# A change to a kernel

A Trainium2 kernel in Tile. Each change is traced through the code before it is run; then its result is given, and at the end why.

## The inputs

From the reference program:

~~~python
D_MODEL = 1024
BATCH = 1
SEQ = 256
DEPTH = 2
N_MIXERS = 2
A_CONFIGS = ((128, 1), (512, 4), (2048, 16))
A_GROUPS = len(A_CONFIGS)
A_HEADS = 16
A_HEAD_DIM = D_MODEL // A_HEADS
A_WIDTH = A_HEADS * A_HEAD_DIM
N_BUCKETS = 32
MAX_DISTANCE = 2048
B_HEADS = 4
B_DK = D_MODEL // 2 // B_HEADS
B_DV = D_MODEL // B_HEADS
B_QK = B_HEADS * B_DK
B_V = B_HEADS * B_DV
B_GATE_RANK = 16
B_TAU = 16.0
B_CHUNK = 64
B_IN = 2 * B_QK + B_V + B_GATE_RANK + B_V
D_FF = 2816
CONV_W = 3
EPS = 1e-6
NEG_INF = -1e30
N_A = (DEPTH + 1) // 2
N_B = DEPTH // 2
kernel_name = "hybrid_dilated_gla_convffn"
_drawn_inputs = setup_inputs
def setup_inputs(seed: int = 0) -> dict:
    key = jax.random.key(seed)
    ks = jax.random.split(key, 24)
    f32 = jnp.float32
    nrm = lambda k, shape, s: jax.random.normal(k, shape, f32) * s
    D = D_MODEL
    return {
        "x": nrm(ks[0], (BATCH, SEQ, D), 1.0),
        "c": nrm(ks[1], (BATCH, D), 1.0),
        "w_in_a": nrm(ks[2], (N_A, D, A_GROUPS * 3 * A_WIDTH), D ** -0.5),
        "w_out_a": nrm(ks[3], (N_A, A_WIDTH, D), A_WIDTH ** -0.5),
        "rel_bias": nrm(ks[4], (N_BUCKETS, A_GROUPS * A_HEADS), 0.5),
        "w_in_b": nrm(ks[5], (N_B, D, B_IN), D ** -0.5),
        "w_gate_b": nrm(ks[6], (N_B, B_GATE_RANK, B_QK), B_GATE_RANK ** -0.5),
        "b_gate_b": nrm(ks[7], (N_B, B_QK), 0.1),
        "gnorm_b": 1.0 + nrm(ks[8], (N_B, B_DV), 0.02),
        "w_out_b": nrm(ks[9], (N_B, B_V, D), B_V ** -0.5),
        "norm_mix": 1.0 + nrm(ks[10], (DEPTH, D), 0.02),
        "norm_ffn": 1.0 + nrm(ks[11], (DEPTH, D), 0.02),
        "w_ada": nrm(ks[12], (DEPTH, D, 6 * D), 0.5 * D ** -0.5),
        "b_ada": nrm(ks[13], (DEPTH, 6 * D), 0.02),
        "w_up": nrm(ks[14], (DEPTH, D, 2 * D_FF), D ** -0.5),
        "conv_w": nrm(ks[15], (DEPTH, CONV_W, 2 * D_FF), CONV_W ** -0.5),
        "conv_b": nrm(ks[16], (DEPTH, 2 * D_FF), 0.02),
        "w_down": nrm(ks[17], (DEPTH, D_FF, D), D_FF ** -0.5),
        "norm_final": 1.0 + nrm(ks[18], (D,), 0.02),
    }
def setup_inputs(seed=0):
    import zlib
    import numpy as np
    out = dict(_drawn_inputs(seed))
    spreads = {}
    factors = {'b_gate_b': 6.001,
     'gnorm_b': 8.0,
     'norm_mix': 6.756,
     'norm_ffn': 6.659,
     'conv_b': 6.834,
     'norm_final': 2.894}
    for name, (base, spread) in spreads.items():
        noise = np.random.default_rng([zlib.crc32(name.encode()), seed]).standard_normal(out[name].shape)
        drawn = base * np.exp(spread * noise) if base else spread * noise
        out[name] = __import__('jax').numpy.asarray(drawn.astype(out[name].dtype))
    for name, factor in factors.items():
        out[name] = (out[name] * factor).astype(out[name].dtype)
    return out
~~~

## The kernel

This version passes the check below.

~~~python
import math
from contextlib import ExitStack
import numpy as np
import concourse.bass as bass
import concourse.tile as tile
from concourse import mybir
from concourse.masks import make_identity
from concourse._compat import with_exitstack
F32 = mybir.dt.float32
EXP_LN = "natural_log_exp_and_others"
F32R = mybir.dt.float32r
U32 = mybir.dt.uint32
AF = mybir.ActivationFunctionType
ALU = mybir.AluOpType
P = 128
D = 1024
T = 256
KT = D // P
E = 64
NPAIR = 8
NG = 3
FF = 2816
NFF = FF // P
NH_B = 4
CH = 64
EPS = 1e-6
NEG = -1e30
CONFIGS = ((128, 1), (512, 4), (2048, 16))
N_BUCKETS = 32
MAX_DISTANCE = 2048
ROWS = ((0, 512), (2, 256), (1, 256))
NROW = 1024
BCOLS = 2 * P + T + 1
C_BADA = 0
C_NMIX = C_BADA + 96
C_NFFN = C_NMIX + 16
C_NFIN = C_NFFN + 16
C_CW = C_NFIN + 8
C_CB = C_CW + 2 * 3 * 44
C_BG = C_CB + 2 * 44
C_GN = C_BG + 4
C_END = C_GN + 2
ADA_ORDER = [x for kt in range(KT) for x in ((0, kt), (1, kt))]
ADA_ORDER += [(2, kt) for kt in range(KT)]
ADA_ORDER += [x for kt in range(KT) for x in ((3, kt), (4, kt))]
ADA_ORDER += [(5, kt) for kt in range(KT)]
@with_exitstack
def trunk(ctx: ExitStack, tc: tile.TileContext, I, out):
    nc = tc.nc
    PSUM = bass.MemoryType.PSUM
    const = ctx.enter_context(tc.tile_pool(name="const", bufs=1))
    state = ctx.enter_context(tc.tile_pool(name="state", bufs=1))
    wraw = ctx.enter_context(tc.tile_pool(name="wraw", bufs=4))
    wspl = ctx.enter_context(tc.tile_pool(name="wspl", bufs=3))
    tmp = ctx.enter_context(tc.tile_pool(name="tmp", bufs=3))
    psum = ctx.enter_context(tc.tile_pool(name="psum", bufs=2, space=PSUM))
    dram = ctx.enter_context(tc.tile_pool(name="dram", bufs=1, space=bass.MemoryType.DRAM))
    cycle = iter("pstpstst" * 1000)
    def bank(name="ps", tag=None):
        tag = tag or next(cycle)
        return psum.tile([P, 512], F32, tag=tag, name=name, bufs={"p": 2, "s": 3, "t": 3}[tag])
    mm = nc.tensor.matmul
    def exp_ln_after(last):
        with tc.issue_after(last.ins):
            nc.scalar.preload_act_table_set(EXP_LN)
    c_row = wspl.tile([P, 2048], F32, tag="whi", name="c_row")
    nc.sync.dma_start(c_row[:1, :D], I["c"])
    x_all = state.tile([P, KT, T], F32, name="x_all")
    x = [x_all[:, kt, :] for kt in range(KT)]
    for i in range(2):
        nc.sync.dma_start(x_all[:, 4 * i : 4 * i + 4, :], I["xT"][:, 4 * i : 4 * i + 4, :])
    small = const.tile([P, C_END], F32, name="small")
    nc.sync.dma_start(small, I["small"])
    def col(at):
        return small[:, at : at + 1]
    ones_row = const.tile([1, P], F32, name="ones_row")
    nc.vector.memset(ones_row, 1.0)
    ones_d = const.tile([P, P], F32, name="ones_d")
    nc.vector.memset(ones_d, 1.0 / D)
    ones_v = const.tile([P, P], F32, name="ones_v")
    nc.vector.memset(ones_v, 1.0 / 256)
    eps = const.tile([P, 1], F32, name="eps")
    nc.vector.memset(eps, EPS)
    ident = const.tile([P, P], F32, name="ident")
    make_identity(nc, ident)
    c_bc = const.tile([P, D], F32, name="c_bc")
    for n in range(2):
        ps = bank("cb", "t")
        mm(ps, ones_row, c_row[:1, 512 * n : 512 * n + 512], start=True, stop=True)
        silu = nc.scalar.activation(c_bc[:, 512 * n : 512 * n + 512], ps, AF.Silu)
    exp_ln_after(silu)
    mod = {}
    def ada_chunk(l, n, engines="vv"):
        raw = wraw.tile([P, 2048], F32, tag="raw", name="ada_raw")
        nc.sync.dma_start(raw, I["w_ada"][l, n])
        for s in range(2):
            piece, kt = ADA_ORDER[2 * n + s]
            dot = tmp.tile([P, 1], F32, tag="dot", name="dot", bufs=4)
            w = raw[:, D * s : D * s + D]
            if engines[s] == "v":
                nc.vector.tensor_tensor_reduce(
                    w, w, c_bc, op0=ALU.mult, op1=ALU.add, scale=1.0, scalar=0.0, accum_out=dot,
                )
            else:
                nc.gpsimd.tensor_tensor(w, w, c_bc, op=ALU.mult)
                nc.scalar.activation(w, w, AF.Identity, accum_out=dot)
            m = state.tile([P, 1], F32, tag=f"mod{l}{piece}{kt}", name="mod")
            b = col(C_BADA + 48 * l + 8 * piece + kt)
            if piece in (1, 4):
                g = col((C_NMIX if piece == 1 else C_NFFN) + 8 * l + kt)
                sc = tmp.tile([P, 1], F32, tag="sc", name="sc", bufs=4)
                nc.vector.tensor_scalar(sc, dot, b, 1.0, op0=ALU.add, op1=ALU.add)
                nc.vector.tensor_tensor(m, sc, g, op=ALU.mult)
            else:
                nc.vector.tensor_tensor(m, dot, b, op=ALU.add)
            mod[l, piece, kt] = m
    def split(src, n, pool=True):
        raw = wraw.tile([P, 2048], F32, tag="raw", name="raw")
        nc.sync.dma_start(raw[:, :n], src)
        hi = wspl.tile([P, 2048], F32R, tag="whi", name="whi")
        lo = wspl.tile([P, 2048], F32R, tag="wlo", name="wlo")
        for i in range(0, n, n // 2):
            c = slice(i, i + n // 2)
            nc.scalar.copy(hi[:, c], raw[:, c])
        cuts = [0, n // 2, n] if not pool else [0, 3 * n // 8, 3 * n // 4, n]
        for i, (a, b) in enumerate(zip(cuts, cuts[1:])):
            eng = nc.gpsimd if i == 2 else nc.vector
            eng.tensor_tensor(lo[:, a:b], raw[:, a:b], hi[:, a:b].bitcast(F32), op=ALU.subtract)
        return hi, lo
    def mm3(ps, a, b, start, stop):
        mm(ps, a[0], b[0], start=start, stop=False)
        mm(ps, a[0], b[1], start=False, stop=False)
        mm(ps, a[1], b[0], start=False, stop=stop)
    def hpart(name, dt, n=KT):
        return [state.tile([P, T], dt, tag=f"{name}{k}", name=name) for k in range(n)]
    def rstd_of(squares, ones, tag=None):
        ps = bank("ms", tag)
        for i, sq in enumerate(squares):
            mm(ps[:, :T], ones, sq, start=(i == 0), stop=(i == len(squares) - 1))
        ln = tmp.tile([P, T], F32, tag="ln", name="ln", bufs=2)
        nc.scalar.activation(ln, ps[:, :T], AF.Ln, bias=eps[:, 0:1])
        r = tmp.tile([P, T], F32, tag="rstd", name="rstd", bufs=2)
        nc.scalar.activation(r, ln, AF.Exp, scale=-0.5)
        return r
    sums = {}
    def add_square(kt):
        sq = tmp.tile([P, T], F32, tag="sq", name="sq")
        nc.scalar.activation(sq, x[kt], AF.Square)
        if kt in (0, KT - 1):
            sums[kt > 0] = sq
        else:
            acc = tmp.tile([P, T], F32, tag="sqacc", name="sqacc")
            nc.vector.tensor_tensor(acc, sums[0], sq, op=ALU.add)
            sums[0] = acc
    h_hi, h_lo = hpart("hhi", F32R), hpart("hlo", F32R)
    def by_residue(ap):
        return ap.rearrange("p (i r) -> p r i", r=2)
    def in_order(ap):
        return ap.rearrange("p (r i) -> p i r", r=2)
    def grouped(ap):
        return ap.rearrange("p (r i) -> p r i", r=2)
    def normed(l, sub, squares=None):
        r = rstd_of(squares or [sums[0], sums[1]], ones_d)
        for kt in range(KT):
            xr = tmp.tile([P, T], F32, tag="xr", name="xr")
            a, sh = mod[l, 3 * sub + 1, kt], mod[l, 3 * sub, kt]
            nc.vector.scalar_tensor_tensor(xr, x[kt], a[:, 0:1], r, op0=ALU.mult, op1=ALU.mult)
            src, hi, lo = xr[:, :], h_hi[kt][:, :], h_lo[kt][:, :]
            if (l, sub) == (0, 0):
                src, hi, lo = by_residue(src), grouped(hi), grouped(lo)
            nc.scalar.activation(hi, src, AF.Identity, bias=sh[:, 0:1])
            nc.vector.scalar_tensor_tensor(
                lo, src, sh[:, 0:1], hi.bitcast(F32), op0=ALU.add, op1=ALU.subtract
            )
        return [(h_hi[kt], h_lo[kt]) for kt in range(KT)]
    def residual(l, sub, kt, ps):
        g = mod[l, 3 * sub + 2, kt]
        nc.vector.scalar_tensor_tensor(x[kt], ps, g[:, 0:1], x[kt], op0=ALU.mult, op1=ALU.add)
    def parts(w, at, n=P):
        return w[0][:, at : at + n], w[1][:, at : at + n]
    tab = const.tile([33, 48], F32, name="tab")
    nc.sync.dma_start(tab[:32, :], I["rel_bias"])
    nc.vector.memset(tab[32:33, :], 1.0)
    oh = wspl.tile([P, 2048], F32, tag="whi", name="oh")
    nc.sync.dma_start(oh[:33, :NROW], I["onehot"])
    rows = wspl.tile([P, 2048], F32, tag="wlo", name="rows")
    at = 0
    for g, n in ROWS:
        ps = bank("rows", "s")
        c = slice(at, at + n)
        mm(ps[:16, :n], tab[:, 16 * g : 16 * g + 16], oh[:33, c], start=True, stop=True)
        nc.vector.tensor_copy(rows[:16, c], ps[:16, :n])
        at += n
    rows_d = dram.tile([16, NROW], F32, name="rows_d")
    nc.sync.dma_start(rows_d, rows[:16, :NROW])
    at_pool = tc.tile_pool(name="att", bufs=2)
    att = at_pool.__enter__()
    def load_bias(u):
        b = att.tile([P, 2, BCOLS], F32, tag="bias", name="bias")
        r = rows_d[:, :]
        for hh in range(2):
            at = r.offset + (2 * u + hh) * NROW
            src = bass.AP(r.tensor, at, [[2, P], [1, T + 1]])
            nc.sync.dma_start(b[:, hh, 2 * P :], src)
            src = bass.AP(r.tensor, at + 512, [[1, P], [256, 2], [1, P]])
            nc.sync.dma_start(b[:, hh, 0 : 2 * P].rearrange("p (g x) -> p g x", g=2), src)
        return b
    squares = []
    for kt in range(KT):
        sq = att.tile([P, T], F32, tag=f"ohi{kt}", name="sq", bufs=1)
        if kt % 2:
            nc.vector.tensor_tensor(sq, x[kt], x[kt], op=ALU.mult)
        else:
            nc.scalar.activation(sq, x[kt], AF.Square)
        squares.append(sq)
    w0 = []
    for kt in range(KT):
        ada_chunk(0, kt, "pv")
        w0.append(split(I["w0"][kt], 15 * P, pool=False))
    h = normed(0, 0, squares=squares)
    o_hi, o_lo = [], []
    rest = [(0, n) for n in range(8, 24)] + [(1, n) for n in range(24)]
    def next_ada():
        if rest:
            ada_chunk(*rest.pop(0))
    def attend(u, q, k, v, bias):
        p_t = []
        for hh in range(2):
            e = slice(E * hh, E * hh + E)
            p = att.tile([P, 2, 512], F32, tag="prob", name="prob")
            m = tmp.tile([P, 8], F32, tag="m", name="m")
            b = bias[:, hh, :]
            for n in range(2):
                s = bank("s", "s")
                mm(s[:, 0:T], q[0][e, P * n : P * n + P], k[0][e, :], start=True, stop=True)
                for g in (1, 2):
                    c = slice(P * n, P * n + P)
                    mm(s[:, P * g + P : P * g + 2 * P], q[g][e, c], k[g][e, c], start=True, stop=True)
                first = BCOLS - 2 + n
                back = bass.AP(b.tensor, b.offset + first, [b.ap[0], [T - 1 - first, 2], [-1, T]])
                nc.vector.tensor_tensor_reduce(
                    p[:, n, :].rearrange("p (a b) -> p a b", a=2), s.rearrange("p (a b) -> p a b", a=2), back,
                    op0=ALU.add, op1=ALU.max, scale=1.0, scalar=-3e38, accum_out=m[:, n : n + 1],
                )
            nc.vector.tensor_scalar(m[:, 2:4], m[:, 0:2], -1.0, None, op0=ALU.mult)
            for n in range(2):
                nc.scalar.activation(p[:, n, :], p[:, n, :], AF.Exp, bias=m[:, 2 + n : 3 + n],
                                     accum_out=m[:, 4 + n : 5 + n])
            nc.vector.reciprocal(m[:, 6:8], m[:, 4:6])
            dg = att.tile([P, 2, P], F32, tag="dg", name="dg")
            for n in range(2):
                nc.vector.tensor_scalar(dg[:, n, :], ident, m[:, 6 + n : 7 + n], None, op0=ALU.mult)
            pt = att.tile([P, 2, 512], F32, tag="pt", name="pt")
            for n in range(2):
                t = bank("t", "t")
                for j in range(2):
                    keys = by_residue(p[:, j, 0:T])[:, n, :]
                    mm(t[:, P * j : P * j + P], keys, dg[:, j, :], start=True, stop=True)
                for g in (1, 2):
                    mm(t[:, P * g + P : P * g + 2 * P], p[:, n, P * g + P : P * g + 2 * P], dg[:, n, :],
                       start=True, stop=True)
                (nc.vector.tensor_copy if n else nc.scalar.copy)(pt[:, n, :], t)
            p_t.append(pt)
        po = bank("po", "t")
        for n in range(2):
            for hh in range(2):
                mm(po[E * hh : E * hh + E, :T], v[n][:, E * hh : E * hh + E], p_t[hh][:, n, 0:T],
                   start=(n == 0), stop=False)
        for n in range(2):
            for g in (1, 2):
                for hh in range(2):
                    mm(po[E * hh : E * hh + E, P * n : P * n + P],
                       v[n][:, P * g + E * hh : P * g + E * hh + E],
                       p_t[hh][:, n, P * g + P : P * g + 2 * P], start=False, stop=(n == 1 and g == 2))
        hi = att.tile([P, T], F32R, tag=f"ohi{u}", name="ohi", bufs=1)
        lo = att.tile([P, T], F32R, tag=f"olo{u}", name="olo", bufs=1)
        src, hv, lv = in_order(po[:, :T]), *(z.rearrange("p (i r) -> p i r", r=2) for z in (hi, lo))
        nc.scalar.copy(hv, src)
        nc.vector.tensor_tensor(lv, src, hv.bitcast(F32), op=ALU.subtract)
        o_hi.append(hi)
        o_lo.append(lo)
    def evacuate(q, k, g, pq, pk):
        nc.scalar.mul(q[g], pq, 0.125)
        if g == 0:
            nc.vector.tensor_copy(k[g].rearrange("p (i r) -> p i r", r=2), in_order(pk))
        else:
            nc.vector.tensor_copy(k[g], pk)
    for u in range(NPAIR):
        bias = load_bias(u)
        q = [att.tile([P, T], F32, tag=f"q{g}", name="q") for g in range(NG)]
        k = [att.tile([P, T], F32, tag=f"k{g}", name="k") for g in range(NG)]
        v = [att.tile([P, NG * P], F32, tag=f"v{t}", name="v") for t in range(2)]
        if u == 0:
            b0 = [bank("pqk", tg) for tg in "ssspp"]
            pqk = [b[:, T * i : T * i + T] for b in b0[:3] for i in range(2)]
            pv = b0[3:]
            b1 = [bank("pqk", "t") for _ in range(3)]
            pqk1 = [b[:, T * i : T * i + T] for b in b1 for i in range(2)]
            for kt in range(KT):
                s, e = kt == 0, kt == KT - 1
                for i in range(2 * NG):
                    mm3(pqk[i][:, :T], parts(w0[kt], P * i), h[kt], s and i % 2 == 0, e and i % 2 == 1)
                wv = parts(w0[kt], 6 * P, NG * P)
                for t in range(2):
                    ht = [y[:, P * t : P * t + P] for y in h[kt]]
                    mm3(pv[t][:, : NG * P], ht, wv, s, e)
                for i in range(2 * NG):
                    mm3(pqk1[i], parts(w0[kt], 9 * P + P * i), h[kt], s and i % 2 == 0, e and i % 2 == 1)
        if u < 2:
            for g in range(NG):
                evacuate(q, k, g, (pqk, pqk1)[u][2 * g], (pqk, pqk1)[u][2 * g + 1])
        else:
            for g in range(NG):
                w = split(I["wqk"][u - 2, g], 2048)
                pqk = bank("pqk", "p")
                pq, pk = pqk[:, :T], pqk[:, T:]
                for kt in range(KT):
                    s, e = kt == 0, kt == KT - 1
                    mm3(pq[:, :T], parts(w, 2 * P * kt), h[kt], s, False)
                    mm3(pk[:, :T], parts(w, 2 * P * kt + P), h[kt], False, e)
                evacuate(q, k, g, pq, pk)
        if u > 0:
            pv = [bank("pv", "p") for _ in range(2)]
            for half in range(2):
                w = split(I["wv"][u - 1, half], 1536)
                for k4 in range(4):
                    kt = 4 * half + k4
                    wv = parts(w, 384 * k4, 384)
                    for t in range(2):
                        ht = [y[:, P * t : P * t + P] for y in h[kt]]
                        mm3(pv[t][:, :384], ht, wv, kt == 0, kt == KT - 1)
        nc.scalar.copy(v[0], pv[0][:, :384])
        nc.vector.tensor_copy(v[1], pv[1][:, :384])
        attend(u, q, k, v, bias)
        if 0 < u < NPAIR - 1:
            for n in range(3):
                next_ada()
    o = list(zip(o_hi, o_lo))
    def project(src, o, l, sub):
        for n in range(4):
            w = split(src[n], 2048)
            ps = bank("py", "ppst"[n])
            order = [(kt, i) for kt in range(KT) for i in range(2)]
            if n == 3:
                order.sort(key=lambda x: x[1])
            for kt, i in order:
                mm3(ps[:, T * i : T * i + T], parts(w, 2 * P * kt + P * i), o[kt],
                    (kt, i) == order[0], (kt, i) == order[-1])
            for i in range(2):
                residual(l, sub, 2 * n + i, ps[:, T * i : T * i + T])
                add_square(2 * n + i)
    project(I["w_out_a"], o, 0, 0)
    at_pool.__exit__(None, None, None)
    def ffn(l):
        h = normed(l, 1)
        with tc.tile_pool(name=f"ffn{l}", bufs=2) as pool:
            g_hi = [pool.tile([P, T], F32R, tag=f"ghi{i}", name="ghi", bufs=1) for i in range(NFF)]
            g_lo = [pool.tile([P, T], F32R, tag=f"glo{i}", name="glo", bufs=1) for i in range(NFF)]
            for i in range(NFF):
                w = split(I["w_up"][l, i], 2048)
                pab = bank("pab")
                pu = [pab[:, :T], pab[:, T:]]
                for kt in range(KT):
                    for s in range(2):
                        mm3(pu[s][:, :T], parts(w, 2 * P * kt + P * s), h[kt], kt == 0 and s == 0, kt == KT - 1 and s == 1)
                ab = []
                for s in range(2):
                    f = i + NFF * s
                    cw = [col(C_CW + 132 * l + 44 * j + f) for j in range(3)]
                    r = pool.tile([P, T], F32, tag=f"r{s}", name="r")
                    u = pu[s]
                    nc.scalar.activation(r, u[:, :T], AF.Identity, scale=cw[2], bias=col(C_CB + 44 * l + f))
                    nc.vector.scalar_tensor_tensor(r[:, 1:T], u[:, 0 : T - 1], cw[1], r[:, 1:T],
                                                   op0=ALU.mult, op1=ALU.add)
                    nc.vector.scalar_tensor_tensor(r[:, 2:T], u[:, 0 : T - 2], cw[0], r[:, 2:T],
                                                   op0=ALU.mult, op1=ALU.add)
                    ab.append(r)
                sa = pool.tile([P, T], F32, tag="sa", name="sa")
                silu = nc.scalar.activation(sa, ab[0], AF.Silu)
                g32 = pool.tile([P, T], F32, tag="g32", name="g32")
                nc.vector.tensor_tensor(g32, sa, ab[1], op=ALU.mult)
                nc.scalar.copy(g_hi[i], g32)
                nc.vector.tensor_tensor(g_lo[i], g32, g_hi[i].bitcast(F32), op=ALU.subtract)
                if i % (3, 5)[l] == 2 and i < 20:
                    next_ada()
            exp_ln_after(silu)
            for f2 in range(0, KT, 2):
                pd = [bank("pd") for _ in range(2)]
                for half, f in ((0, 0), (0, 1), (1, 0), (1, 1)):
                    w = split(I["w_down"][l, f2 + f, half], 11 * P)
                    for j in range(11):
                        i = 11 * half + j
                        mm3(pd[f][:, :T], parts(w, P * j), (g_hi[i], g_lo[i]), i == 0, i == NFF - 1)
                for f in range(2):
                    residual(l, 1, f2 + f, pd[f][:, :T])
                    add_square(f2 + f)
                    if l == 0 and f2 < 6:
                        next_ada()
    ffn(0)
    gl_pool = tc.tile_pool(name="gla", bufs=1)
    gla = gl_pool.__enter__()
    def gt(shape, name, dt=F32, bufs=1, tag=None):
        return gla.tile(shape, dt, tag=tag or name, name=name, bufs=bufs)
    nbg = gt([P, NH_B], "nbg")
    nc.vector.tensor_scalar(nbg, small[:, C_BG : C_BG + 4], -1.0, None, op0=ALU.mult)
    keep = gt([P, NH_B * T], "keep", tag="D")
    nc.gpsimd.memset(keep, 1.0)
    nc.gpsimd.memset(keep.rearrange("p (n c) -> p n c", c=CH)[:, :, 0:1], 0.0)
    h = normed(1, 0)
    causal = gt([P, P], "causal")
    nc.sync.dma_start(causal, I["causal"])
    w_gl = split(I["w_glr"], 7 * 16 + P)
    w_g = gt([16, 512], "w_g")
    nc.sync.dma_start(w_g, I["w_gate"])
    ps = bank("glr")
    for kt in range(KT):
        mm3(ps[:, :T], parts(w_gl, 16 * kt), h[kt], kt == 0, kt == KT - 1)
    glr = gt([16, T], "glr")
    nc.vector.tensor_copy(glr, ps[:16, :T])
    nz = gt([P, NH_B * T], "nz", tag="A")
    for hd in range(NH_B):
        ps = bank("z")
        mm(ps[:, :T], w_g[:, P * hd : P * hd + P], glr, start=True, stop=True)
        nc.scalar.activation(nz[:, T * hd : T * hd + T], ps[:, :T], AF.Identity,
                             scale=-1.0, bias=nbg[:, hd : hd + 1])
    ea = gt([P, NH_B * T], "ea", tag="B")
    nc.scalar.activation(ea, nz, AF.Abs)
    nc.scalar.activation(ea, ea, AF.Exp, scale=-1.0)
    nc.scalar.activation(ea, ea, AF.Ln, bias=1.0)
    sp = gt([P, NH_B * T], "sp", tag="C")
    nc.vector.scalar_tensor_tensor(sp, nz, 0.0, ea, op0=ALU.max, op1=ALU.add)
    cs = gt([P, NH_B * T], "cs")
    nc.vector.tensor_tensor_scan(cs, keep, sp, 0.0, op0=ALU.mult, op1=ALU.add)
    cs3 = cs.rearrange("p (n c) -> p n c", c=CH)
    last = cs3[:, :, CH - 1 : CH]
    e_q, e_k, e_d = (gt([P, NH_B * T], n, tag=t) for n, t in (("e_q", "A"), ("e_k", "B"), ("e_d", "D")))
    nc.scalar.activation(e_q, cs, AF.Exp, scale=-1.0 / 16)
    nc.scalar.activation(e_k, cs, AF.Exp, scale=1.0 / 16)
    dl = gt([P, NH_B * T], "dl", tag="C")
    nc.vector.tensor_tensor(dl.rearrange("p (n c) -> p n c", c=CH), cs3,
                            last.to_broadcast([P, NH_B * 4, CH]), op=ALU.subtract)
    nc.scalar.activation(e_d, dl, AF.Exp, scale=1.0 / 16)
    dec = gt([P, NH_B * 4], "dec")
    nc.scalar.activation(dec, last.rearrange("p n c -> p (n c)"), AF.Exp, scale=-1.0 / 16)
    pv = [[bank("pv", tg) for _ in range(2)] for tg in "ps"]
    for n in range(4):
        w = split(I["w_v_b"][n], 2048)
        if n:
            next_ada()
        for i in range(2):
            kt = 2 * n + i
            for t in range(2):
                ht = [y[:, P * t : P * t + P] for y in h[kt]]
                for s in range(2):
                    mm3(pv[t][s], ht, parts(w, D * i + 512 * s, 512), kt == 0, kt == KT - 1)
    v = [gt([P, D], f"v{t}") for t in range(2)]
    for t in range(2):
        nc.scalar.copy(v[t][:, 0:512], pv[t][0])
        nc.vector.tensor_copy(v[t][:, 512:D], pv[t][1])
    s_r = []
    for n in range(4):
        w = split(I["w_r_b"][n], 2048)
        pr = bank("pr")
        for kt in range(KT):
            for s in range(2):
                mm3(pr[:, T * s : T * s + T], parts(w, 2 * P * kt + P * s), h[kt],
                    kt == 0 and s == 0, kt == KT - 1 and s == 1)
        r = gt([P, 2, T], f"sr{n}")
        next_ada()
        silu = nc.scalar.activation(r, pr.rearrange("p (a b) -> p a b", a=2), AF.Silu)
        s_r.append(r)
    exp_ln_after(silu)
    o = []
    for hd in range(NH_B):
        w = split(I["w_qk_b"][hd], 2048)
        pqk = bank("pqk", "p")
        pq, pk = pqk[:, :T], pqk[:, T:]
        for kt in range(KT):
            mm3(pq, parts(w, 2 * P * kt), h[kt], kt == 0, False)
            mm3(pk, parts(w, 2 * P * kt + P), h[kt], False, kt == KT - 1)
        c = slice(T * hd, T * hd + T)
        q_t, k_t, k_d = (gt([P, T], nm, bufs=2) for nm in ("q_t", "k_t", "k_d"))
        nc.vector.scalar_tensor_tensor(q_t, pq, P ** -0.5, e_q[:, c], op0=ALU.mult, op1=ALU.mult)
        nc.vector.tensor_tensor(k_t, pk, e_k[:, c], op=ALU.mult)
        nc.vector.tensor_tensor(k_d, pk, e_d[:, c], op=ALU.mult)
        a_t = []
        ps = bank("a", "s")
        for t in range(2):
            c = slice(P * t, P * t + P)
            mm(ps[:, c], k_t[:, c], q_t[:, c], start=True, stop=True)
            a = gt([P, P], f"a{t}", bufs=2)
            nc.gpsimd.memset(a, 0.0)
            nc.vector.copy_predicated(a, causal.bitcast(U32), ps[:, c])
            a_t.append(a)
        ps = bank("kdt", "t")
        kd = gt([P, T], "kdT", bufs=2)
        for t in range(2):
            c = slice(P * t, P * t + P)
            nc.tensor.transpose(ps[:, c], k_d[:, c], ident)
        nc.vector.tensor_copy(kd, ps[:, :T])
        vh = slice(T * hd, T * hd + T)
        st = []
        for n in range(3):
            t, r = n // 2, slice(CH * (n % 2), CH * (n % 2) + CH)
            ps = bank("kv", "stt"[n])
            mm(ps[:, :T], kd[r, P * t : P * t + P], v[t][r, vh], start=True, stop=True)
            s = gt([P, T], f"st{n}")
            if n == 0:
                nc.vector.tensor_copy(s, ps[:, :T])
            else:
                nc.vector.scalar_tensor_tensor(s, st[-1], dec[:, 4 * hd + n : 4 * hd + n + 1], ps[:, :T],
                                               op0=ALU.mult, op1=ALU.add)
            st.append(s)
        po = bank("o", "s")
        for et in range(2):
            ev = slice(T * hd + P * et, T * hd + P * et + P)
            for t in range(2):
                d = po[:, T * et + P * t : T * et + P * t + P]
                mm(d, v[t][:, ev], a_t[t], start=True, stop=False)
                for n in range(2 * t, 2 * t + 2):
                    if n:
                        mm(po[:, T * et + CH * n : T * et + CH * n + CH],
                           st[n - 1][:, P * et : P * et + P], q_t[:, CH * n : CH * n + CH],
                           start=False, stop=(n % 2 == 1))
        sq = gt([P, 2 * T], "osq", bufs=2)
        nc.scalar.activation(sq, po, AF.Square)
        acc = gt([P, T], "oacc", bufs=2)
        nc.vector.tensor_tensor(acc, sq[:, 0:T], sq[:, T : 2 * T], op=ALU.add)
        rr = rstd_of([acc], ones_v, "t")
        for et in range(2):
            i = 2 * hd + et
            on = gt([P, T], "on", bufs=2)
            nc.vector.scalar_tensor_tensor(on, po[:, T * et : T * et + T], col(C_GN + et), rr,
                                           op0=ALU.mult, op1=ALU.mult)
            nc.vector.tensor_tensor(on, on, s_r[hd][:, et, :], op=ALU.mult)
            hi, lo = gt([P, T], f"ohi{i}", F32R), gt([P, T], f"olo{i}", F32R)
            nc.scalar.copy(hi, on)
            nc.vector.tensor_tensor(lo, on, hi.bitcast(F32), op=ALU.subtract)
            o.append((hi, lo))
    project(I["w_out_b"], o, 1, 0)
    gl_pool.__exit__(None, None, None)
    ffn(1)
    with tc.tile_pool(name="fin", bufs=1) as pool:
        y = pool.tile([P, KT, T], F32, name="y")
        xg = pool.tile([P, 2, T], F32, name="xg")
        for kt in range(2):
            nc.gpsimd.tensor_scalar(xg[:, kt, :], x[kt], col(C_NFIN + kt), None, op0=ALU.mult)
        r = rstd_of([sums[0], sums[1]], ones_d)
        for kt in range(2):
            nc.gpsimd.tensor_tensor(y[:, kt, :], xg[:, kt, :], r, op=ALU.mult)
        for kt in range(2, KT):
            nc.vector.scalar_tensor_tensor(y[:, kt, :], x[kt], col(C_NFIN + kt), r, op0=ALU.mult, op1=ALU.mult)
        for eng, a, b in ((nc.sync, 2, 5), (nc.scalar, 0, 2), (nc.sync, 5, 8)):
            eng.dma_start(out[a:b].rearrange("k p t -> p k t"), y[:, a:b, :])
def _bias_onehot():
    oh = np.zeros((33, NROW), np.float32)
    exact = N_BUCKETS // 2
    at = 0
    for g, size in ROWS:
        window, dilation = CONFIGS[g]
        dist = np.arange(512) - 255 if g == 0 else 2 * (np.arange(256) - 127)
        n = np.maximum(dist, exact).astype(np.float32)
        large = exact + (
            np.log(n / np.float32(exact)) / np.float32(math.log(MAX_DISTANCE / exact)) * np.float32(N_BUCKETS - exact)
        ).astype(np.int32)
        bucket = np.where(dist < exact, dist, np.minimum(large, N_BUCKETS - 1))
        ok = (dist >= 0) & (dist <= window) & (dist % dilation == 0) & (dist < T)
        for j in range(size):
            oh[bucket[j] if ok[j] else 32, at + j] = 1.0 if ok[j] else NEG
        at += size
    return oh
def _laid_out(a):
    A = {}
    def vec(v):
        return v.reshape(-1, P).T
    A["c"] = a["c"]
    A["small"] = np.concatenate(
        [vec(a[n]) for n in ("b_ada", "norm_mix", "norm_ffn", "norm_final", "conv_w", "conv_b", "b_gate_b", "gnorm_b")],
        axis=1,
    )
    A["xT"] = a["x"][0].T.reshape(KT, P, T).transpose(1, 0, 2)
    wa = a["w_ada"].reshape(2, D, 6, KT, P)
    wa = np.stack([wa[:, :, p, k, :] for p, k in ADA_ORDER], axis=1)
    A["w_ada"] = wa.reshape(2, 24, 2, D, P).transpose(0, 1, 4, 2, 3).reshape(2, 24, P, 2 * D)
    A["rel_bias"] = a["rel_bias"]
    A["onehot"] = _bias_onehot()
    w = a["w_in_a"][0].reshape(KT, P, NG, 3, NPAIR, P)
    qk = w[:, :, :, 0:2]
    A["w0"] = np.concatenate(
        [
            qk[:, :, :, :, 0].reshape(KT, P, 6 * P),
            w[:, :, :, 2, 0].reshape(KT, P, 3 * P),
            qk[:, :, :, :, 1].reshape(KT, P, 6 * P),
        ],
        axis=2,
    )
    A["wqk"] = qk[:, :, :, :, 2:].transpose(4, 2, 1, 0, 3, 5).reshape(6, NG, P, 2048)
    A["wv"] = w[:, :, :, 2, 1:].reshape(2, 4, P, NG, 7, P).transpose(4, 0, 2, 1, 3, 5).reshape(7, 2, P, 1536)
    def pairs(w):
        n = w.shape[1] // 256
        return w.reshape(KT, P, n, 256).transpose(2, 1, 0, 3).reshape(n, P, 2048)
    A["w_out_a"] = pairs(a["w_out_a"][0])
    A["w_out_b"] = pairs(a["w_out_b"][0])
    wu = a["w_up"].reshape(2, KT, P, 2, NFF, P)
    A["w_up"] = wu.transpose(0, 4, 2, 1, 3, 5).reshape(2, NFF, P, 2048)
    wd = a["w_down"].reshape(2, 2, 11, P, KT, P)
    A["w_down"] = wd.transpose(0, 4, 1, 3, 2, 5).reshape(2, KT, 2, P, 11 * P)
    wb = a["w_in_b"][0]
    A["w_qk_b"] = wb[:, 0:1024].reshape(KT, P, 2, NH_B, P).transpose(3, 1, 0, 2, 4).reshape(NH_B, P, 2048)
    A["w_v_b"] = wb[:, 1024:2048].reshape(4, 2, P, D).transpose(0, 2, 1, 3).reshape(4, P, 2 * D)
    A["w_glr"] = wb[:, 2048:2064].reshape(KT, P, 16).transpose(1, 0, 2).reshape(P, KT * 16)
    A["w_glr"] = np.pad(A["w_glr"], ((0, 0), (0, P - 16)))
    A["w_r_b"] = pairs(wb[:, 2064:])
    A["w_gate"] = a["w_gate_b"][0]
    s, t = np.arange(P)[:, None], np.arange(P)[None, :]
    A["causal"] = ((s // CH == t // CH) & (s <= t)).astype(np.float32)
    return {k: np.ascontiguousarray(v) for k, v in A.items()}
def build(arrays):
    import concourse.bacc as bacc
    nc = bacc.Bacc("TRN2", target_bir_lowering=False, num_devices=1)
    I = {
        k: nc.dram_tensor(f"in_{k}", v.shape, mybir.dt.from_np(v.dtype), kind="ExternalInput").ap()
        for k, v in arrays.items()
    }
    out = nc.dram_tensor("out_y", (KT, P, T), F32, kind="ExternalOutput").ap()
    with tile.TileContext(nc) as tc:
        trunk(tc, I, out)
    return nc
def kernel(**inputs):
    from concourse.bass_utils import run_bass_kernel_spmd
    arrays = _laid_out({k: np.asarray(v) for k, v in inputs.items()})
    nc = build(arrays)
    r = run_bass_kernel_spmd(nc, [{f"in_{k}": v for k, v in arrays.items()}], core_ids=[0])
    y = r.results[0]["out_y"]
    return np.ascontiguousarray(y.reshape(D, T).T.reshape(1, T, D))
~~~

## The check

Each version is built for the chip and then run in the instruction-level simulator with its race detector on. The run must end, and the outputs must be finite and agree with the reference within bounds. A version can fail by a data race, a semaphore race, a deadlock, NaN or inf, wrong values, a read of memory that it has not written, or a refusal by the build. The simulator fills memory that was never written with NaN and refuses most reads of bytes that still belong to an earlier tile. Tile gives a tile its slot at its first write; tiles of one tag take their slots in the order in which the code first writes them, while other ready work may be reordered; a deadlock over slots is found when the kernel is built.

## Change 1, to the kernel above

~~~diff
--- before.py
+++ after.py
@@ -178,23 +178,25 @@
         nc.vector.scalar_tensor_tensor(x[kt], ps, g[:, 0:1], x[kt], op0=ALU.mult, op1=ALU.add)
     def parts(w, at, n=P):
         return w[0][:, at : at + n], w[1][:, at : at + n]
-    tab = const.tile([33, 48], F32, name="tab")
-    nc.sync.dma_start(tab[:32, :], I["rel_bias"])
-    nc.vector.memset(tab[32:33, :], 1.0)
-    oh = wspl.tile([P, 2048], F32, tag="whi", name="oh")
-    nc.sync.dma_start(oh[:33, :NROW], I["onehot"])
-    rows = wspl.tile([P, 2048], F32, tag="wlo", name="rows")
-    at = 0
-    for g, n in ROWS:
-        ps = bank("rows", "s")
-        c = slice(at, at + n)
-        mm(ps[:16, :n], tab[:, 16 * g : 16 * g + 16], oh[:33, c], start=True, stop=True)
-        nc.vector.tensor_copy(rows[:16, c], ps[:16, :n])
-        at += n
-    rows_d = dram.tile([16, NROW], F32, name="rows_d")
-    nc.sync.dma_start(rows_d, rows[:16, :NROW])
     at_pool = tc.tile_pool(name="att", bufs=2)
     att = at_pool.__enter__()
+    def bias_rows():
+        tab = const.tile([33, 48], F32, name="tab")
+        nc.sync.dma_start(tab[:32, :], I["rel_bias"])
+        nc.vector.memset(tab[32:33, :], 1.0)
+        oh = wspl.tile([P, 2048], F32, tag="whi", name="oh")
+        nc.sync.dma_start(oh[:33, :NROW], I["onehot"])
+        rows = wspl.tile([P, 2048], F32, tag="wlo", name="rows")
+        at = 0
+        for g, n in ROWS:
+            ps = bank("rows", "s")
+            c = slice(at, at + n)
+            mm(ps[:16, :n], tab[:, 16 * g : 16 * g + 16], oh[:33, c], start=True, stop=True)
+            nc.vector.tensor_copy(rows[:16, c], ps[:16, :n])
+            at += n
+        rows_d = dram.tile([16, NROW], F32, name="rows_d")
+        nc.sync.dma_start(rows_d, rows[:16, :NROW])
+        return rows_d
     def load_bias(u):
         b = att.tile([P, 2, BCOLS], F32, tag="bias", name="bias")
         r = rows_d[:, :]
@@ -208,15 +210,14 @@
     squares = []
     for kt in range(KT):
         sq = att.tile([P, T], F32, tag=f"ohi{kt}", name="sq", bufs=1)
-        if kt % 2:
-            nc.vector.tensor_tensor(sq, x[kt], x[kt], op=ALU.mult)
-        else:
-            nc.scalar.activation(sq, x[kt], AF.Square)
+        nc.vector.tensor_tensor(sq, x[kt], x[kt], op=ALU.mult)
         squares.append(sq)
     w0 = []
     for kt in range(KT):
-        ada_chunk(0, kt, "pv")
+        ada_chunk(0, kt, "pv" if kt else "vv")
         w0.append(split(I["w0"][kt], 15 * P, pool=False))
+        if kt == 2:
+            rows_d = bias_rows()
     h = normed(0, 0, squares=squares)
     o_hi, o_lo = [], []
     rest = [(0, n) for n in range(8, 24)] + [(1, n) for n in range(24)]
~~~

### Trace

1. The diff, hunk by hunk.
 - Hunk 1 moves the block that builds `tab`, `oh`, `rows` and `rows_d` into a function `bias_rows()`, defined after the `att` pool opens. It touches tag `whi` (3 slots) through `oh`, tag `wlo` (3 slots) through `rows`, PSUM tag `s` (3 banks) through three `bank("rows", "s")`, the const tile `tab` and the DRAM tile `rows_d`.
 - Hunk 2a puts all eight `sq` squares on VectorE; the even ones were ScalarE `AF.Square`. Tiles `ohi{kt}` keep their tags.
 - Hunk 2b makes `ada_chunk(0, 0)` use `"vv"` where it used `"pv"`.
 - Hunk 2c calls `rows_d = bias_rows()` after `w0.append(...)` when `kt == 2`.

2. Names in hunk 1. `load_bias` reads `rows_d` from the enclosing scope. Is it bound in time? The enclosing function assigns it at `kt == 2`, and the first `load_bias(u)` comes in the `for u in range(NPAIR)` loop, so the closure finds it. Inside `bias_rows`, `at` starts at 0 and `rows_d` is a local that is returned. Row widths are 512 + 256 + 256 = 1024 = `NROW`, so `rows[:16, :NROW]` is wholly written before the DMA reads it. `tab` row 32 gets the memset and rows 0..31 the DMA, so the 33-row matmul reads only written bytes. Names and bytes close.

3. Squares. `nc.vector.tensor_tensor(sq, x[kt], x[kt], op=ALU.mult)` is the form that the odd trips already had. Both inputs are the same SBUF tile, starting at partition 0, so no two inputs start in different quadrants. `x_all` arrives by two DMAs before. The values equal those of Square to fp32 rounding. Closed.

4. `"vv"` at `kt = 0`. With `engines[0] == "v"` the branch is `tensor_tensor_reduce(w, w, c_bc, ...)` with `accum_out=dot`, which gives sum(w·c), the same as the multiply on GpSimd followed by the Identity sum. Operands are SBUF fp32 of width 1024, and both branches write `dot` before `m` reads it. Closed.

5. Tag `whi`, in the order of first writes. Before the change: `c_row`, `oh`, `w0[0]`, `w0[1]`, `w0[2]`, `w0[3]`, and so on. `c_row` and `oh` are freed by matmuls that do not depend on the weights, so `w0[0..2]` fill three slots and `w0[3]` waits for `w0[0]`.
 After the change: `c_row` in slot 0, `w0[0]` in slot 1, `w0[1]` in slot 2, `w0[2]` in slot 0 once the two `cb` matmuls have read `c_row`. The next first write is `nc.sync.dma_start(oh[:33, :NROW], I["onehot"])`. All three slots then hold `w0[0]`, `w0[1]` and `w0[2]`, so `oh` needs `w0[0]` hi to be released.

6. Tag `wlo`. After the change: `w0[0]`, `w0[1]`, `w0[2]`, then `rows`. Three slots are full here too, so `nc.vector.tensor_copy(rows[:16, c], ps[:16, :n])` also needs `w0[0]` lo to be released.

7. Who reads `w0[0]` last? Its hi is read by the `lo` subtraction and by the u = 0 block; its lo only by the u = 0 block. Those lines are `mm3(pqk[i][:, :T], parts(w0[kt], P * i), h[kt], ...)` for six i, `mm3(pv[t][:, : NG * P], ht, wv, s, e)`, and `mm3(pqk1[i], parts(w0[kt], 9 * P + P * i), ...)`. A release depends on all accessors, so every `kt = 0` matmul must be issued, those into `pqk` included.

8. Can those matmuls run early, ahead of the code's order? Their other operand is `h[0]`. It needs `rstd_of(squares)` in a bank from `next(cycle)`, whose first letter is `p`, and `mod[0, 0, 0]` and `mod[0, 1, 0]`, which `ada_chunk(0, 0)` gives. None of that needs `oh`. So `h[0]` can be ready, and the operands alone do not block.

9. Their destinations: `b0 = [bank("pqk", tg) for tg in "ssspp"]`. The first three come from tag `s`, and `pqk[0..5]` are halves of these three. Which tiles of tag `s` precede them? The `cb` tiles are tag `t`, and the `ms` tile is tag `p`. The only earlier `s` tiles are the three `rows` banks in `bias_rows`, which the code writes at `kt == 2`, before the u = 0 block. Tiles of one tag are first written in the code's order, so `pqk[0]` cannot be written before the `rows` matmuls have made their first writes.

10. Put together:
 - `mm(ps[:16, :n], tab[...], oh[:33, c], ...)` needs `oh` loaded.
 - `oh` needs a `whi` slot, and the first one freed is that of `w0[0]`.
 - `w0[0]` is freed only after its matmuls into `pqk[0..5]`.
 - Those matmuls make the first writes of `b0[0..2]` in tag `s`, which come after the three `rows` tiles.
 - The `rows` tiles are first written by the matmul at the head of this list.
 The list closes on itself. Three free `s` banks do not help, since the block is the order inside the tag.

11. Is the slot count off by one? At `kt == 1` the list would be `c_row`, `w0[0]`, `w0[1]`, `oh`: `oh` would take the slot of `c_row`, and no cycle would form. The call sits after the append of `kt = 2`, so `w0[2]` has taken that slot: `split` for `kt = 2` writes `hi` by `nc.scalar.copy(hi[:, c], raw[:, c])` before `oh` in code order. The count of three live weights stands.

12. Is there another way out through `wlo`? `rows` would wait for `w0[0]` lo, which the same `pqk` matmuls read (`mm3` reads `a[1]` or `b[1]`). That is a second cycle of the same kind, not an exit.

13. Tag `raw` has 4 slots shared by `ada_raw` and `raw`. `raw` for `kt = 3` is freed by the copy and subtraction into `w0[3]`, which queue behind `oh` in `whi`. This stalls as a consequence and adds no separate fault. `ada_raw` tiles are freed by their own reductions.

14. Weighing. Renamed scopes, the squares and the `"vv"` chunk close with right values and legal operands. No unordered access appears, and the SBUF tiles are the same as before. The fault met first, on every schedule that keeps tag order, is the slot cycle: `oh` behind `w0[0]`, `w0[0]` behind `pqk` in tag `s`, and `pqk` behind `rows`, which reads `oh`. The forecast is that the build's scheduling finds no ready instruction and reports a deadlock over slots.

Verdict before the run: it deadlocks (chance of passing: 4 in 100).

### Result

The version deadlocked.

~~~text
DeadlockException: Deadlock detected!
Tile oh_203 (needed by I-204, InstDMACopy from kernel.py::188) is waiting for a slot of tag 'whi' of pool 'wspl' (bufs=3); all of that tag's slots are held by whi_152, whi_173, whi_194.
Tile ada_raw_301 (needed by I-302, InstDMACopy from kernel.py::95) is waiting for a slot of tag 'raw' of pool 'wraw' (bufs=4); all of that tag's slots are held by raw_230, raw_251, raw_272, raw_293.
If the tiles on a line above must be live at the same time, raise bufs= for their tag or give some of them another tag.
  line 633, in kernel: nc = build(arrays)
  line 627, in build: with tile.TileContext(nc) as tc:
~~~

## Trying a fix

Steps 5 to 10 found this fault: the message's `oh_203` waits in `whi`, bufs=3, and its holders `whi_152`, `whi_173`, `whi_194` are `w0[0]` to `w0[2]`. Step 13's stall is the `ada_raw_301` line. A repair must place `oh` and `rows` before the third weight, as step 11 counts.

~~~diff
--- before.py
+++ after.py
@@ -217,5 +217,5 @@
         ada_chunk(0, kt, "pv" if kt else "vv")
         w0.append(split(I["w0"][kt], 15 * P, pool=False))
-        if kt == 2:
+        if kt == 1:
             rows_d = bias_rows()
     h = normed(0, 0, squares=squares)
~~~

With the call at `kt == 1`, `oh` follows `c_row`, `w0[0]` and `w0[1]` in `whi` and takes the slot of `c_row`; `rows` takes the third `wlo` slot. The DMA into `rows_d` frees `rows`, and the three `rows` matmuls free `oh`, so `w0[2]` gets both slots. From `w0[3]` on, the wait for `w0[0]` is that of the passing kernel. No tile or tag is added; a hidden fault in the squares or `"vv"` is unlikely. Chance of passing: 93 in 100.

The patched version passed the check.

The pass bears out the cause and step 11: the patch cures the fault and gives up one trip of the move's delay. The squares and `"vv"` were not run on a chip. One word is too strong: "A repair must place `oh` and `rows` before the third weight". More slots or tags of their own, as the message offers, would also break the circle, given room.

## Why change 1 failed

The rule is given with the check: tiles of one tag are first written in code order, and, as the message shows, a tile without a free slot waits for a release. So a circle forms when a tile waits for a slot whose release needs a tile that comes, in another tag's order, after one that needs the waiting tile. Before the change, `oh` and `rows` came ahead of every `w0` tile in `whi` and `wlo`, so neither waited for a weight.

On a chip. The build stops while the instructions are being ordered, so no program exists and nothing reaches a chip.

The trace in hindsight. The forecast was right. Steps 5 to 10 decided it. Step 12's second circle holds on recount: the three `rows` banks fill tag `s` until their copies into `rows` run, though the message reports no `wlo` wait and that circle was not run alone. Step 13 is borne out by the message's line on `ada_raw_301`. The patched version keeps the VectorE squares and `"vv"`, so its pass bears out steps 3 and 4 for the check. The step from tag order to a blocked `pqk` rests on code, since the message names only `whi` and `raw`.

To carry over. When setup code that borrows a rotating tag is moved into a loop whose tiles stay live until later instructions, count that tag's live tiles at the call. If no slot is free, check whether those instructions need a result of the moved code, or a tile whose tag order puts the moved code's tiles ahead.
